# A change to a kernel

A Trainium2 kernel in raw Bass. Each change is traced through the code before it is run; then its result is given, and at the end why.

## The inputs

From the reference program:

~~~python
D_MODEL = 2048
BATCH = 1
SEQ = 128
DEPTH = 2
DEC_BATCH = 1
DEC_SEQ = 128
PAST_LEN = 128
GRID_W = 64
HEAD_DIM = 128
N_HEADS_A = D_MODEL // (2 * HEAD_DIM)
N_HEADS_B = D_MODEL // (2 * HEAD_DIM)
N_KV_B = max(1, N_HEADS_B // 4)
G_B = N_HEADS_B // N_KV_B
NA_ROWS = 8
NA_COLS = 16
WIN_B = 128
BLK = 128
D_RNN = D_MODEL
N_RG_BLOCKS = 16
RG_BLOCK = D_RNN // N_RG_BLOCKS
CONV_W = 4
CONV_PAD_L = 2
RG_C = 8.0
D_FF = 4 * D_MODEL
ROPE_BASE = 10000.0
EPS = 1e-6
NEG = -1e30
N_ATT_LAYERS = (DEPTH + 1) // 2
N_REC_LAYERS = DEPTH // 2
QA_W = N_HEADS_A * HEAD_DIM
QB_W = N_HEADS_B * HEAD_DIM
KVB_W = N_KV_B * HEAD_DIM
D_ATT_IN = 3 * QA_W + QB_W + 2 * KVB_W
D_ATT_OUT = QA_W + QB_W
kernel_name = "hybrid_diffusion_na_swa_rglru_step"
~~~

The reference program's inputs, by name, type and shape:

~~~text
x_prompt: float32 [1, 128, 2048]
x_sample: float32 [1, 128, 2048]
c: float32 [1, 2048]
cache_a_k: float32 [1, 1, 128, 8, 128]
cache_a_v: float32 [1, 1, 128, 8, 128]
cache_b_k: float32 [1, 1, 128, 2, 128]
cache_b_v: float32 [1, 1, 128, 2, 128]
state_rg_fwd: float32 [1, 1, 2048]
state_rg_bwd: float32 [1, 1, 2048]
c_ctx: float32 [2048]
w_ada: float32 [2, 2048, 12288]
b_ada: float32 [2, 12288]
g_pre_mix: float32 [2, 2048]
g_post_mix: float32 [2, 2048]
g_pre_ffn: float32 [2, 2048]
g_post_ffn: float32 [2, 2048]
w_att_in: float32 [1, 2048, 4608]
w_att_out: float32 [1, 2048, 2048]
sink_b: float32 [1, 2, 4]
rpb_a: float32 [1, 8, 15, 31]
w_rec_in: float32 [1, 2048, 4096]
conv_w: float32 [1, 4, 2048]
conv_b: float32 [1, 2048]
w_rg_a: float32 [1, 2, 16, 128, 128]
b_rg_a: float32 [1, 2, 2048]
w_rg_x: float32 [1, 2, 16, 128, 128]
b_rg_x: float32 [1, 2, 2048]
rg_lambda: float32 [1, 2, 2048]
w_rec_out: float32 [1, 2048, 2048]
w_ff1: float32 [2, 2048, 8192]
w_ff2: float32 [2, 8192, 2048]
~~~

## The kernel

This version passes the check below. Parts that the changes do not touch are left out, as marked.

~~~python
import concourse.bass as bass
from concourse import mybir
from contextlib import ExitStack
D = 2048
T = 128
NG = 2
P = 128
KC = D // P
FF = 4 * D
HD = 128
NA = 8
NKV = 2
QKV_W = 3 * NA * HD + NA * HD + 2 * NKV * HD
QA0, KA0, VA0, QB0, KB0, VB0 = 0, 1024, 2048, 3072, 4096, 4352
GRID_W = 64
# ... lines 16 to 18 left out
BLK = 512
QKV_BLOCKS = QKV_W // BLK
TILE = 4
NRAW = 4
NSPLIT = 4
GELU_C = 0.7978845608028654
class Sweep:
    def __init__(self, name, mode, weight, col0, n, tiles, out, blocks=None):
        self.name, self.mode, self.weight, self.col0, self.n, self.tiles, self.out, self.blocks = \
            name, mode, weight, col0, n, tiles, out, blocks
        self.deep = blocks is not None
        if self.deep:
            self.order = [(at, t) for t in range(tiles) for at in range(n)]
        elif out == "op":
            self.order = [(at, t) for t in range(tiles) for at in (0, 1)] + [(2, 0)]
            self.order += [(2 + k, t - k) for t in range(1, tiles) for k in range(2)] + [(3, tiles - 1)]
        else:
            self.order = [(at, t) for at in range(n) for t in range(tiles)]
        self.taken = 0
class Tile4:
    def __init__(self, kind, p, **of):
        self.kind, self.p = kind, p
        self.s, self.at, self.t, self.m, self.sum = (of.get(k) for k in ("s", "at", "t", "m", "sum"))
        self.b, self.a = of.get("b"), of.get("a")
        if kind == "M":
# ... lines 44 to 51 stand in the diff
ADA += [(1, b, "cols") for b in range(17, 20)]
ADA += [(1, b, "gate") for b in range(20, 24)]
ATT_ADA = (12, 13, 14, 15)
NORM_FILL = {"ff1_0": 20, "rec_in_a": 37, "ff1_1": 44}
FF1_ADA, FF1_DIRECT = (7, 10, 13, 16, 24, 27, 30, 33, 41, 44, 47, 50), (20, 37, 54)
LAST_DIRECT = (20, 37)
FF2_ADA = (0, 2, 4, 6, 9, 13, 17, 21, 26, 30, 34, 38, 43, 44, 45, 46, 47, 49, 51, 53)
FF2_DIRECT = (7, 24, 41, 58)
def layout(n, ada, direct):
    order = ""
    for m in range(n):
        order += "A" * list(ada).count(m) + "M" + "D" * (m in direct)
    return order
# ... lines 65 to 73 stand in the diff
    ("rec_in_a", "rec_in_a", "MAAAAMAAMAMAM" + "AM" * 8 + "MMM"),
    ("rec_in_b", "rec_in_b", "M" + "AM" * 12 + "MMM"),
    ("rec_out", "rec_out", "M" * 16),
    ("ff1_1", "ff1_1", "MAAAAMAAMAMAM" + layout(64, (), LAST_DIRECT)[5:]),
    ("ff2_1", "ff2_1", "M" * 64),
]
def plan(w):
    S = {s.name: s for s in (
        Sweep("att_in", "token", w["att_in"], 0, 9, 4, "qkv", blocks=(6, 7, 8, 0, 2, 4, 1, 3, 5)),
        Sweep("att_out", "token", w["att_out"], 0, 4, 4, "op"),
        Sweep("ff1_0", "feature", w["ff1_0"], 0, 16, 4, "hidden"),
        Sweep("ff2_0", "token", w["ff2_0"], 0, 4, 16, "op"),
        Sweep("rec_in_a", "feature", w["rec_in"], 0, 4, 4, "xr"),
        Sweep("rec_in_b", "feature", w["rec_in"], 4, 4, 4, "gr"),
        Sweep("rec_out", "token", w["rec_out"], 0, 4, 4, "op"),
        Sweep("ff1_1", "feature", w["ff1_1"], 0, 16, 4, "hidden"),
        Sweep("ff2_1", "token", w["ff2_1"], 0, 4, 16, "op"),
    )}
    seq, secs = [], {}
    m = ada = token = feature = 0
    for name, sweep, order in SECTIONS:
        tiles = []
        for kind in order:
            if kind == "A":
                tiles.append(Tile4("A", len(seq), b=ada // TILE, a=ada % TILE))
                ada += 1
            elif kind == "D":
                assert ada % TILE == 0
                tiles.append(Tile4("D", None, b=ada // TILE))
                ada += TILE
                continue
            else:
# ... lines 106 to 110 left out
                tiles.append(T4)
# ... lines 112 to 114 left out
                elif T4.end and s.mode == "token":
                    token += 1
                elif T4.end:
                    feature += 1
            seq.append(tiles[-1])
        secs[name] = tiles
    assert all(s.taken == s.n * s.tiles for s in S.values()) and ada == TILE * len(ADA)
    return S, secs, seq
def hybrid_step(nc, A, out):
# ... lines 124 to 130 left out
    W = {
        "att_in": tiles_of(A["w_att_in"][0]), "att_out": tiles_of(A["w_att_out"][0]),
        "rec_in": tiles_of(A["w_rec_in"][0]), "rec_out": tiles_of(A["w_rec_out"][0]),
        "ff1_0": tiles_of(A["w_ff1"][0]), "ff1_1": tiles_of(A["w_ff1"][1]),
        "ff2_0": tiles_of(A["w_ff2"][0]), "ff2_1": tiles_of(A["w_ff2"][1]),
# ... lines 136 to 139 left out
    with ctx:
# ... lines 141 to 149 left out
        gate = sb("gate", [P, NG, D])
        R = sb("R", [P, 16384])
        cond = sb("cond", [P, KC, 32])
        ada_sum = sb("ada_sum", [P, BLK])
        ada_rows = sb("ada_rows", [P, BLK], fp32r)
        bias_rows = sb("bias_rows", [P, BLK])
        gain_rows = sb("gain_rows", [P, BLK])
        ada_cols = sb("ada_cols", [P, 2, KC, NG])
        ident = sb("ident", [P, P])
        flip = sb("flip", [P, P])
        sel = sb("sel", [P, 4])
        sel_r = sb("sel_r", [P, 2], fp32r)
        sel_half = sel[:, 0:2]
        vec_a = sb("vec_a", [P, 96])
        vec_r = sb("vec_r", [P, 13 * KC])
        window = sb("window", [P, T])
        rope_cos = sb("rope_cos", [P, 64])
        rope_sin = sb("rope_sin", [P, 64])
        rpb = sb("rpb", [P, 4, T])
        th_a = rpb[:, :, :].rearrange("p (d h) t -> p d (h t)", d=2)
# ... lines 170 to 175 stand in the diff
            "hidden_tail": tuple(R[:, o:o + 1024].rearrange("p (a n) -> p a n", a=2) for o in (14336, 15360)),
            "gate": tuple(gate[:, g, 1024:2048].rearrange("p (a n) -> p a n", a=2) for g in range(NG)),
            "hidden_head": tuple(R[:, o:o + 1024].rearrange("p (a n) -> p a n", a=2) for o in (0, 1024)),
        }
        qkv = R[:, 0:NG * QKV_W].rearrange("p (g n) -> p g n", g=NG)
        o = NG * QKV_W
        ctx_k = R[:, o:o + 1280].rearrange("p (h d) -> p h d", d=HD)
        ctx_v = R[:, o + 1280:o + 2560].rearrange("p (h d) -> p h d", d=HD)
        o += 2560
        q_t = R[:, o:o + 1024].rearrange("p (g h t) -> p g h t", g=NG, h=4)
        k_t = R[:, o + 1024:o + 2048].rearrange("p (g h t) -> p g h t", g=NG, h=4)
        rpb_far = R[:, o + 2048:o + 2560].rearrange("p (h t) -> p h t", h=4)
        biases = (rpb, rpb_far)
        prob_s = R[:, o + 2560:o + 3584].rearrange("p (h t) -> p h t", h=4)
        prob_p = R[:, o + 3584:o + 4096].rearrange("p (h t) -> p h t", h=4)
        pc_t = R[:, o + 4096:o + 4608].rearrange("p (h t) -> p h t", h=4)
        rope_a = R[:, o + 4096:o + 4352].rearrange("p (h a f) -> p h a f", h=4, a=2)
        rope_b = R[:, o + 4352:o + 4608].rearrange("p (h a f) -> p h a f", h=4, a=2)
        xc = R[:, 0:4096].rearrange("p (c g t) -> p c g t", g=NG, t=T)
        gr = R[:, 4096:8192].rearrange("p (c t) -> p c t", t=NG * T)
        w_rg = R[:, 8192:9216].rearrange("p (s k j) -> p s k j", s=2, k=4)
        xr = R[:, 9216:10240].rearrange("p (c g t) -> p c g t", c=4, g=NG)
        gel = R[:, 9216:10240].rearrange("p (c n) -> p c n", c=4)
        decay = R[:, 10240:12288].rearrange("p (c d n) -> p c d n", c=4, d=2)
        drive = R[:, 12288:14336].rearrange("p (c d n) -> p c d n", c=4, d=2)
        root = R[:, 14336:16384].rearrange("p (c d n) -> p c d n", c=4, d=2)
        diag = R[:, 0:256].rearrange("p (g t) -> p g t", g=NG)
        h_mod = R[:, 256:1280].rearrange("p (s c g t) -> p s c g t", s=2, c=2, g=NG)
        diag_first = R[:, 11776:12032].rearrange("p (g t) -> p g t", g=NG)
        h_first = R[:, 12032:13056].rearrange("p (s c g t) -> p s c g t", s=2, c=2, g=NG)
        junk = R[:, 4096:8192].rearrange("p (a n) -> p a n", a=4)
        stage = R[:, 2048:2048 + 3 * P].rearrange("p (a k) -> p a k", a=3)
        lam_t = R[:, 3072:3072 + 6 * 2 * KC].rearrange("p (a k) -> p a k", a=6)
        silu_t = R[:, 3584:3584 + 2 * NG * KC].rearrange("p (a k) -> p a k", a=2)
# ... lines 210 to 222 left out
        ps = [ctx.enter_context(nc.psum_tensor(f"bank{i}", [P, BLK], fp32)) for i in range(8)]
# ... lines 224 to 243 left out
        ada_fin = sem("ada_fin")
# ... lines 245 to 313 left out
        ACT_READS, DVE_READS, BANK_OF, BANK_FREED = [], [], [], {}
        act_n = dve_n = 0
        held = {}
        for T4 in (T4 for T4 in ms if T4.end):
# ... lines 318 to 334 left out
        def ada_index(layer, col):
            return [x[:2] for x in ADA].index((layer, col))
        ADA_AT = {}
        for T4 in SEQ:
            if T4.kind == "A" and T4.a == TILE - 1 and T4.b >= 2 and T4.b not in ATT_ADA:
                after = [x.m for x in SEQ[T4.p:] if x.kind == "M"]
                ADA_AT[after[0]] = T4.b
        PIECE_AT, DIRECT, PIECE_BLOCK = {}, {}, []
        for name, tiles in SEC.items():
            for k, T4 in enumerate(tiles):
                if T4.kind == "D":
                    last = max(x.m for x in tiles[:k] if x.kind == "M")
                    for i in range(KC):
                        assert last - KC + 1 + i not in PIECE_AT
                        PIECE_AT[last - KC + 1 + i] = (T4.b, i, len(PIECE_AT))
                    DIRECT[T4.b] = name, len(PIECE_AT)
                    PIECE_BLOCK += [T4.b] * KC
                    assert last + 2 not in ADA_AT
                    ADA_AT[last + 2] = T4.b
        for name, b in NORM_FILL.items():
            m = next(T4.m for T4 in SEC[name] if T4.kind == "M")
            for at in [at for at, done in ADA_AT.items() if done in (b, b + 1)]:
                del ADA_AT[at]
            ADA_AT[m + 3], ADA_AT[m + 4] = b, b + 1
        first = next(T4.m for T4 in SEC["att_out"] if T4.kind == "M")
        ADA_AT[first + 4] = ADA_AT.pop(first + 2)
        assert sorted(list(ADA_AT.values()) + list(ATT_ADA)) == list(range(2, len(ADA)))
        def gates_to(b):
            return sum(x[2] == "gate" for x in ADA[:b])
# ... lines 364 to 369 stand in the diff
        def ada_rows_of(b):
            return 32 * NG if b in DIRECT else P
        def m0(section):
            return next(T4.m for T4 in SEC[section] if T4.kind == "M")
        def sum_at(section, blk):
            return next(T4.sum for T4 in SEC[section] if T4.kind == "M" and T4.blk == blk)
        RG_GATES_AT, RG_TANHS_AT, RG_DRIVE_AT, RG_SCAN_AT = (0, 2, 3, 5), (2, 3, 5, 7), (3, 4, 6, 7), (0, 1, 3, 5)
        NORM_BANKS = (6, 7, 5)
        PIECES = [(g, c, c + 1024) for g in range(NG) for c in (0, 1024)]
        LAST_PIECES = PIECES[:2] + [(1, c, c + BLK) for c in range(0, D, BLK)]
        PROB_BANKS = ((0, 1, 2), (0, 1, 2), (0, 1, 2), (5, 6, 7))
        VALUE_BANKS = ((3, 2), (3, 2), (3, 2), (5, 6))
        NORM_BEFORE = ("att_in_0", "ff1_0", "rec_in_a", "ff1_1")
        NORM_ADA = {0: 8, 1: 20, 2: 28, 3: 44}
        def RES_RSTD(n, g):
            return 3 * n - 1 + g
        def NORM_RSTD(n):
            return 3 * n + 1
# ... lines 388 to 401 left out
        def _(sp):
            def transfer(T4):
                if T4.kind == "M":
                    w, col = T4.s.weight[T4.t], (T4.s.col0 + T4.blk) * BLK
                else:
                    layer, block_col, _ = ADA[T4.b]
                    w, col = W_ada[layer][T4.a], block_col * BLK
                for q in range(2):
                    if T4.p >= NRAW:
                        old = SEQ[T4.p - NRAW]
                        if old.kind == "M":
                            sp.wait_ge(lo_ready, 2 * old.m + q + 1)
                        elif q == 0:
                            sp.wait_ge(ada_used, TILE * old.b + old.a + 1)
                    sp.dma_start(raw[:, T4.p % NRAW, 2 * q:2 * q + 2, :], w[:, 2 * q:2 * q + 2, col:col + BLK])\
                        .then_inc(raw_landed[T4.p % NRAW][q], 16)
            def piece(b, i, n):
                layer, col, _ = ADA[b]
                if i < 2:
                    if DIRECT[b][0] == "ff1_0":
# ... lines 422 to 430 stand in the diff
                sp.dma_start(DIRECT_IN[direct_home(b)][1][:, i % 2, :], W_ada[layer][i // TILE][:, i % TILE, col * BLK:(col + 1) * BLK])\
                    .then_inc(piece_landed[i % 2], 16)
            pieces_with = {ms[m - 2].p + NRAW: PIECE_AT[m] for m in PIECE_AT}
            assert len(pieces_with) == len(PIECE_AT)
            sp.dma_start(stage[0:96, 0, :], A["vectors"][0:96, :]).then_inc(vec_a_landed, 16)
            sp.dma_start(ident[:, :], A["ident"]).then_inc(id_landed, 16)
            sp.dma_start(sel[:, :], A["sel"]).then_inc(id_landed, 16)
            for T4 in SEQ:
                transfer(T4)
                if T4.p in pieces_with:
                    piece(*pieces_with[T4.p])
            for k, (g, c0, c1) in enumerate(LAST_PIECES):
                sp.wait_ge(x_ready, 12 + k + 1)
                sp.dma_start(out["y_prompt" if g == 0 else "y_sample"][0][:, c0:c1], x[:, g, c0:c1]).then_inc(y_stored, 16)
            sp.wait_ge(y_stored, 16 * len(LAST_PIECES))
        @block.gpsimd
        def _(pool):
            def ada_loads(b):
                layer, col, kind = ADA[b]
                if b > 0:
                    pool.wait_ge(ada_freed, b)
                src = A["b_ada"][layer:layer + 1, col * BLK:(col + 1) * BLK]
                pool.dma_start(bias_rows[0:2 * NG, :], src.broadcast_to([2 * NG, BLK])).then_inc(bias_landed, 16)
                if kind == "gate":
                    name, at = ("g_post_ffn", col - 20) if col >= 20 else ("g_post_mix", col - 8)
                    pool.wait_ge(ada_fin, b)
# ... lines 457 to 480 left out
            def load_rpb(quad):
                to = biases[quad]
                for r in range(2):
                    for rk in range(2):
# ... lines 485 to 487 left out
                        pool.dma_start(to[GRID_W * r:GRID_W * (r + 1), :, GRID_W * rk:GRID_W * (rk + 1)], src)\
# ... lines 489 to 507 left out
            ada_loads_of("att_out")
# ... lines 509 to 512 left out
            ada_loads_of("ff2_0")
# ... lines 514 to 536 left out
            pool.wait_ge(stored, 16 * 6)
        @block.tensor
        def _(pe):
            ada_done = set()
            def ada_tile(T4):
                if T4.p in ada_done:
                    return
                ada_done.add(T4.p)
                pe.wait_ge(*landed(T4, 0))
                if T4.a == 0 and T4.b - 1 in ATT_ADA:
                    pe.wait_ge(ada_fin, T4.b)
                elif T4.a == 0 and T4.b > 0:
                    pe.wait_ge(ada_freed, T4.b)
                for j in range(TILE):
                    if j == 2:
                        pe.wait_ge(*landed(T4, 1))
                    mm = nc.tensor.matmul(ps[4][32 * j:32 * j + 32, :], cond[:, TILE * T4.a + j, :],
                                          raw[:, T4.p % NRAW, j, :], start=(T4.a == 0), stop=(T4.a == TILE - 1))
# ... lines 555 to 564 stand in the diff
                for T4 in [T4 for T4 in SEC[section] if T4.kind == "A"][n0:n1]:
                    ada_tile(T4)
            def opening(n, section):
                norm_fill(section, 0, TILE)
                if n == 3:
                    pe.wait_ge(state_rows_ready, 1)
                turn_normed(n, 0, 3)
                norm_fill(section, TILE, TILE + 2)
            def ada_end(b):
                if ADA[b][2] == "cols":
                    pe.wait_ge(ada_freed, b + 1)
                else:
                    pe.wait_ge(ada_row, gates_to(b) + 1)
                if b > 0:
                    pe.wait_ge(ada_fin, b)
                rows = ada_rows_of(b)
                if ADA[b][2] == "cols":
                    to = ps[4 if b in ATT_ADA else 5]
                    for m in range(BLK // P):
                        mm = nc.tensor.matmul(to[:, NG * m:NG * m + NG], ada_sum[0:rows, m * P:(m + 1) * P],
                                              sel_half[0:rows, :], start=True, stop=True)
                else:
                    for g in range(NG):
                        mm = nc.tensor.matmul(ps[5 + g][:, :], sel_r[0:rows, g:g + 1].broadcast_to([rows, P]),
                                              ada_rows[0:rows, :], start=True, stop=True)
                mm.then_inc(ada_small, 1)
            def token_half(bank, h, g, hh, begin, end):
                for k in range(2):
# ... lines 593 to 598 left out
                    mm = nc.tensor.matmul(o, lo, w_hi[:, h, k, :], start=False, stop=(end and k == 1))
                return mm
            def feature_half(h, m, hh, begin, end):
                for k in range(2):
# ... lines 603 to 605 left out
                    mm = nc.tensor.matmul(ps[m][:, 0:NG * T], w_lo[:, h, k, m * P:(m + 1) * P],
                                          xt[:, c, 0:NG * T], start=False, stop=(end and k == 1))
                return mm
            def rg_gates(it, j):
# ... lines 610 to 612 left out
                if n == 0:
                    pe.wait_ge(ada_fin, ada_index(1, 11) + 1)
                else:
                    pe.wait_ge(gates_read, n)
                for k in range(4):
                    at = (k % 2) * NG * T
                    mm = nc.tensor.matmul(ps[6 + k // 2][:, at:at + NG * T], w_rg[:, j % 2, k, :],
                                          xc[:, bass.ds(n, 1), :, :].rearrange("p o g t -> p (o g) t"), start=True, stop=True)
                mm.then_inc(gates_done, 1)
            def main_tile(T4):
                s, k = T4.s, T4.sum
                lanes = NG if s.mode == "token" else BLK // P
                whole = s.deep or T4.t < s.tiles - 1
# ... lines 626 to 633 left out
                for q in range(2):
# ... lines 635 to 643 left out
                    if whole:
                        for lane in range(lanes):
                            mm = half(lane, q, s.deep and q == 1)
                            if s.deep and q == 1 and lane == 0:
                                mm.then_inc(g0_done, 1)
                        mm.then_inc(half_used, 1)
                if not whole:
                    for lane in range(lanes):
                        for q in range(2):
                            mm = half(lane, q, q == 1)
                            if lane == lanes - 1:
                                mm.then_inc(half_used, 1)
                            elif q == 1:
                                mm.then_inc(g0_done if s.mode == "token" else chunk_done, 1)
            def last_tiles(pair):
                for g in range(NG):
                    for T4 in pair:
                        for q in range(2):
# ... lines 662 to 664 left out
                            mm = token_half(BANK_OF[T4.sum], h % NSPLIT, g, hh, False, T4 is pair[1] and q == 1)
                            if g == 1:
                                mm.then_inc(half_used, 1)
                    if g == 0:
                        mm.then_inc(g0_done, 1)
            def section(name):
                last = [T4 for T4 in SEC[name] if T4.kind == "M"][-2:]
                for T4 in SEC[name]:
# ... lines 673 to 683 left out
                    if name == "att_out" and T4.at == 0 and T4.t == 0:
                        pe.wait_ge(heads_ready, 3)
                    if name == "att_out" and T4.at == 1 and T4.t == 0:
                        ada_tile(att_tiles[18])
                        att_turn_probs(3)
                    if name == "att_out" and T4.at == 0 and T4.t == 1:
                        ada_tile(att_tiles[19])
                        att_values(3)
                    if T4.m in ADA_AT:
                        b = ADA_AT[T4.m]
                        if name in ("att_in_1", "att_in_2") and ADA[b][2] == "gate":
                            pe.wait_ge(mod_ready, 2 * int(name[-1]) + 4)
                        if name == "att_in_3":
# ... lines 697 to 699 left out
                    if name in ("att_in_0", "att_in_1", "att_in_2") and T4.at == 6:
                        turn_first(int(name[-1]) + 1)
                    if name == "att_in_3" and T4.at < 3:
# ... lines 703 to 708 left out
            def turn_first(q):
                pe.wait_ge(diag_ready, 1)
                for j in range(2 * q, 2 * q + 2):
                    if j == 4:
                        pe.wait_ge(mod_ready, 4)
                    elif j == 6:
                        pe.wait_ge(ada_fin, ada_index(0, 8) + 1)
                    elif j >= 2:
                        pe.wait_ge(mod_ready, j - 1)
                    for c in range(2):
                        for g in range(NG):
                            at = (c * NG + g) * T
                            mm = nc.tensor.matmul(ps[6 + j % 2][:, at:at + T], x[:, g, (2 * j + c) * P:(2 * j + c + 1) * P],
                                                  diag_first[:, g, :], start=True, stop=True)
                    mm.then_inc(turned, 1)
            def turn_normed(n, j0, j1):
                pe.wait_ge(diag_ready, n + 1)
                for j in range(j0, j1):
                    if j == 2:
                        pe.wait_ge(ada_fin, NORM_ADA[n])
                    if j >= 3:
                        pe.wait_ge(mod_ready, n * KC // 2 + j - 2)
                    for c in range(2):
                        for g in range(NG):
                            at = (c * NG + g) * T
                            mm = nc.tensor.matmul(ps[NORM_BANKS[j % 3]][:, at:at + T], x[:, g, (2 * j + c) * P:(2 * j + c + 1) * P],
                                                  diag[:, g, :], start=True, stop=True)
                    mm.then_inc(turned, 1)
            def turn_ctx_k(bank, h0, n):
                for j in range(n):
                    mm = nc.tensor.transpose(ps[bank][:, j * T:(j + 1) * T], ctx_k[:, h0 + j, :], ident[:, :])
                return mm
            def turn_bias(bank, quad):
                return nc.tensor.matmul(ps[bank][:, :], flip[:, :], biases[quad][:, :, :], start=True, stop=True)
            def att_prepare(step):
                if step == 0:
                    pe.wait_ge(ada_fin, ada_index(0, 9) + 1)
                    pe.wait_ge(mod_ready, KC // 2)
                    pe.wait_ge(cache_landed, 16 * 4)
                    turn_ctx_k(6, 0, 4)
                    turn_ctx_k(7, 4, 4).then_inc(ctx_turned, 1)
                elif step == 1:
                    pe.wait_ge(ctx_copied, 1)
                    pe.wait_ge(const_landed, 16 * 5)
                    pe.wait_ge(rpb_landed, 16 * 8)
                    turn_ctx_k(6, NA, NKV)
                    turn_bias(7, 0).then_inc(ctx_turned, 1)
                else:
                    pe.wait_ge(ctx_copied, 2)
                    turn_bias(6, 1).then_inc(ctx_turned, 1)
            def att_turn(i):
                _, q0, k0, _, h0, nk = heads_of(i)
                if i == 0:
                    pe.wait_ge(out_read_dve, QKV_DONE)
                if i >= 2:
                    pe.wait_ge(heads_ready, i - 1)
                    pe.wait_ge(roped, 3)
                for g in range(NG):
                    for j in range(4):
                        nc.tensor.transpose(ps[g][:, j * T:(j + 1) * T], qkv[:, g, q0 + j * HD:q0 + (j + 1) * HD], ident[:, :])
                for j in range(nk):
                    for g in range(NG):
                        o = ps[2 + g][:, j * T:(j + 1) * T]
                        mm = nc.tensor.transpose(o, qkv[:, g, k0 + j * HD:k0 + (j + 1) * HD], ident[:, :])
                mm.then_inc(qk_turned, 1)
            def att_scores(i):
# ... lines 775 to 777 left out
                for j in range(4):
                    kj = j if near else 0
                    for bank, g, keys in ((5, 0, k_t[:, 0, kj, :]), (6, 1, k_t[:, 1, kj, :]), (7, 1, ctx_k[:, h0 + kj, :])):
                        mm = nc.tensor.matmul(ps[bank][:, j * T:(j + 1) * T], q_t[:, g, j, :], keys, start=True, stop=True)
                mm.then_inc(scores_done, 1)
            def att_turn_probs(i):
                own_p, own_s, context = (ps[b] for b in PROB_BANKS[i])
                pe.wait_ge(probs_ready, i + 1)
                for j in range(4):
                    nc.tensor.transpose(own_p[:, j * T:(j + 1) * T], prob_p[:, j, :], ident[:, :])
                    nc.tensor.transpose(own_s[:, j * T:(j + 1) * T], prob_s[:, j, 0:T], ident[:, :])
                    mm = nc.tensor.transpose(context[:, j * T:(j + 1) * T], prob_s[:, j, T:2 * T], ident[:, :])
                mm.then_inc(probs_turned, 1)
            def att_values(i):
# ... lines 792 to 795 left out
                for j in range(nk):
                    n = 4 * T // nk
                    cols = slice(j * n, (j + 1) * n)
                    keys = slice(q0 + j * n, q0 + (j + 1) * n)
                    vj = slice(v0 + j * HD, v0 + (j + 1) * HD)
                    nc.tensor.matmul(ps[own][:, cols], qkv[:, 0, vj], qkv[:, 0, keys], start=True, stop=True)
                    nc.tensor.matmul(ps[lat][:, cols], qkv[:, 1, vj], qkv[:, 1, keys], start=True, stop=False)
                    mm = nc.tensor.matmul(ps[lat][:, cols], ctx_v[:, h0 + j, :],
                                          pc_t[:, j * (4 // nk):(j + 1) * (4 // nk), :], start=False, stop=True)
                mm.then_inc(pv_done, 1)
            for s in S.values():
                s.xt_ready = None
            S["att_in"].xt_ready = (xt_ready, 0, 1)
            S["att_out"].xt_ready = (heads_ready, 0, 2)
# ... lines 810 to 834 left out
            att_tiles = [T4 for T4 in SEC["att_out"] if T4.kind == "A"]
# ... lines 836 to 860 left out
            section("att_out")
            opening(1, "ff1_0")
            section("ff1_0")
            section("ff2_0")
# ... lines 865 to 872 left out
        def _(act):
            split_done = set()
            def split(m, q):
# ... lines 876 to 881 left out
                if T4.s.tiles == 16:
# ... lines 883 to 887 left out
                if T4.s.tiles == 16 and T4.blk % 2 == 0:
# ... lines 889 to 892 left out
            def split_early(name, h0, h1):
                for h in range(h0, h1):
                    split(m0(name) + h // 2, h % 2)
# ... lines 896 to 936 left out
            def rg_tanhs(it, j):
                n = 4 * it + j
                steps.n, steps.ahead = 0, n * 2
# ... lines 940 to 942 left out
                for d in range(2):
                    cols = [vec_r[:, bass.ds(base + d * KC + n, 1)] for base in (B_A, LAM, B_X)]
                    fast = decay_cols[:, bass.ds(d * KC + n, 1)]
                    steps(nc.scalar.activation(th_a[:, d, :], ps[6][:, d * NG * T:(d + 1) * NG * T],
                                               ACT.Tanh, scale=0.5, bias=cols[0]))
                    nc.scalar.activation(root[:, j, d, :], th_a[:, d, :], ACT.Tanh, scale=cols[1], bias=cols[1])
                    nc.scalar.activation(decay[:, j, d, :], th_a[:, d, :], ACT.Exp, scale=fast, bias=fast)
                    e = nc.scalar.activation(drive[:, j, d, :], ps[7][:, d * NG * T:(d + 1) * NG * T],
                                             ACT.Tanh, scale=0.5, bias=cols[2])
# ... lines 952 to 974 left out
            def section(name):
                for T4 in SEC[name]:
# ... lines 977 to 980 left out
                    for q in range(2):
                        hh = 2 * T4.t + q
                        split(m, q)
                        if q == 1 and name in ("att_in_0", "att_in_1", "att_in_2") and T4.at == 8:
# ... lines 985 to 988 left out
                        if q == 1 and name == "att_in_3" and T4.at in (1, 2):
# ... lines 990 to 1074 left out
            steps = Steps(act, act_step)
            hidden0 = {"ff2_0": 0, "ff2_1": 4 * FF // BLK}
# ... lines 1077 to 1086 left out
            flush("att_in_3")
# ... lines 1088 to 1091 left out
            for i in range(4):
                if i == 3:
                    split_early("att_out", 4, 6)
# ... lines 1095 to 1097 left out
                else:
                    split_early("att_out", 6, 8)
# ... lines 1100 to 1102 left out
                if i < 2:
                    att_copy_qk(i + 2)
                    split_early("att_out", 2 * i, 2 * i + 2)
            section("att_out")
            closing("att_out", 1, "ff1_0")
            norm(1, "ff1_0", 4)
            section("ff1_0")
            section("ff2_0")
            closing("ff2_0", 2, "rec_in_a")
# ... lines 1112 to 1133 left out
        def _(dve):
            steps = Steps(dve, dve_step)
            V = nc.vector
            split_done = set()
            def split(m, q):
# ... lines 1139 to 1145 left out
                if T4.s.tiles == 16 and T4.blk % 2 == 0:
# ... lines 1147 to 1151 left out
            def split_early(name, h0, h1):
                for h in range(h0, h1):
                    split(m0(name) + h // 2, h % 2)
            def token_out(T4, g):
# ... lines 1156 to 1167 left out
                elif not s.deep:
                    dve.wait_ge(out_read_act, ACT_READS[k] + g + 1)
                    dst = gate[:, g, T4.blk * BLK:(T4.blk + 1) * BLK]
# ... lines 1171 to 1183 left out
            def out(T4):
                if T4.s.mode == "token":
                    if T4.s.out == "op":
                        dve.wait_ge(ada_fin, gate_of(T4))
# ... lines 1188 to 1192 left out
            def direct_product(b, i, n, g):
                sums, pieces = DIRECT_IN[direct_home(b)]
                if g == 0:
# ... lines 1196 to 1198 left out
                    elif n:
# ... lines 1200 to 1221 left out
            def ada_rows_out(b):
                if b not in NORM_FILL.values():
                    ada_sum_out(b)
                if ADA[b][2] == "gate":
                    ada_split(b)
            def ada_store(b):
                layer, col, kind = ADA[b]
                dve.wait_ge(ada_small, b + 1)
                if kind == "cols":
                    at = (col - 12 if col >= 12 else col) * 4 * NG
                    flat = rope_sin if layer == 1 and col >= 12 else ada_cols[:, :, :, :].rearrange("p a c g -> p (a c g)")
                    V.tensor_copy(flat[:, at:at + 4 * NG], ps[4 if b in ATT_ADA else 5][:, 0:4 * NG]).then_inc(ada_fin, 1)
                else:
                    at = (col - 20 if col >= 20 else col - 8) * BLK
                    dve.wait_ge(gain_landed, 16 * (gates_to(b) + 1))
                    for g in range(NG):
                        e = V.tensor_tensor(gate[:, g, at:at + BLK], ps[5 + g][:, :], gain_rows[:, :], ALU.mult)
                    e.then_inc(ada_fin, 1)
            out_done = set()
            def section(name):
                for T4 in SEC[name]:
# ... lines 1243 to 1246 left out
                    for q in range(2):
                        hh = 2 * T4.t + q
                        split(m, q)
                        if q == 1 and name in ("att_in_0", "att_in_1", "att_in_2") and T4.at == 8:
# ... lines 1251 to 1256 left out
                            V.tensor_copy(state_rows, ps[6][0:2 * KC, 0:P]).then_inc(state_rows_ready, 1)
                        if q == 1 and name == "att_in_3" and T4.at in (2, 3):
                            add_window(T4.at - 2)
                        if q == 1 and name == "att_in_3" and 4 <= T4.at < 7:
                            rope(T4.at - 4)
                        if ms[m - T4.t - 1].s.out == "xr" and T4.s.mode == "feature" and hh == 3:
                            convolve(ms[m - T4.t - 1].blk)
                        if s.out == "gr":
                            if T4.blk > 0 and hh in RG_SCAN_AT:
                                rg_scan(T4.blk - 1, RG_SCAN_AT.index(hh))
                            if hh in RG_DRIVE_AT:
                                rg_drive(T4.blk, RG_DRIVE_AT.index(hh))
                            if T4.blk > 0 and hh == 3:
                                gelu_arguments(T4.blk - 1)
                            if T4.blk > 0 and hh == 6:
                                outputs(T4.blk - 1)
                        if m in PIECE_AT:
                            direct_product(*PIECE_AT[m], q)
                    if m in ADA_AT:
                        ada_rows_out(ADA_AT[m])
                    if m - 1 in ADA_AT:
# ... lines 1278 to 1284 stand in the diff
                out(T4)
                out_done.add(T4.m)
            def mean_of(sums, gs):
                steps(V.tensor_reduce(mean[:, gs], sums[:, gs, :], AX, ALU.add))
                V.tensor_scalar(mean[:, gs], mean[:, gs], 1.0 / D, EPS, ALU.mult, ALU.add).then_inc(mean_ready, 1)
            def token_mean(name, g):
                T4 = [x for x in SEC[name] if x.kind == "M"][-1]
                out_done.add(T4.m)
                dve.wait_ge(ada_fin, gate_of(T4))
                token_out(T4, g)
                mean_of(ssq, slice(g, g + 1))
            def residual(n, g, pieces):
                dve.wait_ge(out_read_dve, DVE_READS[sum_at(OP_SECTIONS[n - 1], 3)] + g + 1)
                dve.wait_ge(rstd_ready, RES_RSTD(n, g))
                for g_, c0, c1 in pieces:
                    if g_ == g:
                        V.scalar_tensor_tensor(out=x[:, g, c0:c1], in0=gate[:, g, c0:c1], scalar=rstd[:, g:g + 1],
                                               in1=x[:, g, c0:c1], op0=ALU.mult, op1=ALU.add).then_inc(x_ready, 1)
# ... lines 1303 to 1312 left out
            def norm_scale(n, ahead, h):
# ... lines 1314 to 1318 left out
                to = diag_first if n == 0 else diag
                for g in range(NG):
                    e = V.tensor_scalar(to[:, g, :], ident[:, :], rstd[:, g:g + 1], None, ALU.mult)
                e.then_inc(diag_ready, 1)
            def norm(n, gain, ahead, h0):
                cols = ada_last if n == 3 else ada_cols
                dve.wait_ge(ada_fin, NORM_ADA[n])
                steps(V.scalar_tensor_tensor(out=gs, in0=cols[:, 1], scalar=1.0,
# ... lines 1327 to 1333 left out
                for j in range(KC // 2):
# ... lines 1335 to 1337 left out
                    for c in range(2):
                        for g in range(NG):
                            at = (c * NG + g) * T
                            e = V.tensor_scalar(h_mod[:, j % 2, c, g, :], ps[NORM_BANKS[j % 3]][:, at:at + T],
                                                gs[:, 2 * j + c, g:g + 1], cols[:, 0, 2 * j + c, g:g + 1],
# ... lines 1343 to 1349 left out
            def norm_first(q):
                cs = slice(4 * q, 4 * q + 4)
                dve.wait_ge(ada_fin, ada_index(0, 4 + q) + 1)
                steps(V.scalar_tensor_tensor(out=gs[:, cs], in0=ada_cols[:, 1, cs], scalar=1.0,
# ... lines 1354 to 1377 left out
            def rope(n):
                c0, c1 = ((QB0, QB0 + BLK), (QB0 + BLK, KB0), (KB0, VB0))[n]
                dve.wait_ge(out_read_dve, DVE_READS[ms[m0("att_in_3") + n].sum] + NG)
# ... lines 1381 to 1386 left out
                steps(V.tensor_tensor(rope_b[:, 0:h], x1, sin, ALU.mult))
                V.tensor_tensor(x1, x1, cos, ALU.mult)
                steps(V.tensor_tensor(x2, x2, cos, ALU.mult))
# ... lines 1390 to 1397 left out
            def att_max(i):
# ... lines 1399 to 1406 left out
                steps(V.tensor_reduce(mx[:, 1, :], prob_s, AX, ALU.max))
                if not near:
                    sinks = sink[:, 4 * (i - 2):4 * (i - 1)].unsqueeze(1).broadcast_to([P, NG, 4])
                    steps(V.tensor_tensor(mx, mx, sinks, ALU.max))
                    steps(V.tensor_tensor(sink_e, sinks, mx, ALU.subtract))
                V.tensor_scalar(mx, mx, -1.0, None, ALU.mult).then_inc(max_ready, 1)
            def att_norm(i):
                dve.wait_ge(exp_done, i + 1)
                if i >= 2:
                    steps(V.tensor_tensor(den, den, sink_e, ALU.add))
                steps(V.reciprocal(den, den))
# ... lines 1418 to 1432 left out
            def decay_rates():
# ... lines 1434 to 1439 left out
                steps(V.tensor_scalar(L[2], L[1], 2.0, None, ALU.add))
                steps(V.reciprocal(L[2], L[2]))
                steps(V.tensor_tensor(L[2], L[1], L[2], ALU.mult))
                steps(V.tensor_tensor(L[3], L[2], L[2], ALU.mult))
                steps(V.tensor_scalar(L[4], L[3], 1.0 / 17, None, ALU.mult))
                for k in range(15, 1, -2):
                    steps(V.scalar_tensor_tensor(out=L[4], in0=L[4], scalar=1.0 / k, in1=L[3], op0=ALU.add, op1=ALU.mult))
                steps(V.scalar_tensor_tensor(out=L[4], in0=L[4], scalar=1.0, in1=L[2], op0=ALU.add, op1=ALU.mult))
                steps(V.tensor_scalar(L[5], lam, -1.0, 0.0, ALU.mult, ALU.max))
                steps(V.scalar_tensor_tensor(out=L[5], in0=L[4], scalar=2.0, in1=L[5], op0=ALU.mult, op1=ALU.add))
# ... lines 1450 to 1501 left out
            def gelu_arguments(blk):
                dve.wait_ge(gelu_square, blk + 1)
                V.scalar_tensor_tensor(out=gel, in0=gel, scalar=GELU_C, in1=gr[:, bass.ds(4 * blk, 4), :],
                                       op0=ALU.add, op1=ALU.mult).then_inc(gelu_arg, 1)
            def outputs(blk):
                dve.wait_ge(gelu_tanh, blk + 1)
                V.scalar_tensor_tensor(out=gel, in0=gel, scalar=1.0, in1=gr[:, bass.ds(4 * blk, 4), :],
                                       op0=ALU.add, op1=ALU.mult).then_inc(gelu_ready, 1)
                dve.wait_ge(gelu_ready, blk + 1)
                dve.wait_ge(scanned, 4 * blk + 4)
                y = xc[:, bass.ds(4 * blk, 4)].rearrange("p c g t -> p c (g t)")
                V.scalar_tensor_tensor(out=y, in0=gel, scalar=0.25, in1=y, op0=ALU.mult, op1=ALU.mult)\
                    .then_inc(y_ready, 1)
            def y_rest(p0, p1):
                for pair in range(p0, p1):
                    dve.wait_ge(y_hi, pair + 1)
                    V.tensor_tensor(xt[:, 2 * pair:2 * pair + 2, NG * T:2 * NG * T],
# ... lines 1519 to 1524 stand in the diff
            V.memset(ssq_x, 0.0).then_inc(cleared, 1)
            dve.wait_ge(vec_turned, 1)
            V.tensor_copy(vec_a[:, :], ps[5][:, 0:96]).then_inc(vec_ready, 1)
            dve.wait_ge(cond_tanh, 1)
            steps(V.scalar_tensor_tensor(out=silu_t[:, 1, :], in0=silu_t[:, 0, :], scalar=1.0, in1=vec_a[:, 0:2 * KC],
                                         op0=ALU.add, op1=ALU.mult))
            for part in range(2):
                e = V.tensor_scalar(cond[:, :, part * NG:(part + 1) * NG].rearrange("p c g -> p g c"),
                                    silu_t[:, 1, :].rearrange("p (g c) -> p g c", g=NG), 0.5, None, ALU.mult)
            e.then_inc(cond_ready, 1)
            dve.wait_ge(id_landed, 32)
            steps(V.tensor_copy(sel_r[:, :], sel[:, 0:2]))
            V.tensor_scalar(sel_half, sel_half, 0.5, None, ALU.mult).then_inc(sel_ready, 1)
            dve.wait_ge(vec_turned, 2)
# ... lines 1539 to 1544 stand in the diff
            ada_rows_out(1)
            ada_store(1)
            norm_first(0)
            for q in range(4):
                section(f"att_in_{q}")
            flush("att_in_3")
            att_copy_qk(0)
            ada_rows_out(ATT_ADA[0])
            ada_store(ATT_ADA[0])
            att_max(0)
            att_copy_qk(1)
            att_norm(0)
            for i in range(4):
                if i < 3:
                    ada_rows_out(ATT_ADA[i + 1])
                else:
                    split_early("att_out", 4, 6)
                att_copy_probs(i)
                if i < 3:
                    ada_store(ATT_ADA[i + 1])
                    att_max(i + 1)
                else:
                    split_early("att_out", 6, 8)
                att_heads(i)
                if i < 2:
                    att_copy_qk(i + 2)
                if i < 3:
                    att_norm(i + 1)
# ... lines 1573 to 1581 stand in the diff
            closing("ff2_0", 2, "rec_in_a", 3 * KC)
            section("rec_in_a")
            section("rec_in_b")
            split_early("rec_out", 0, 2)
            flush("rec_in_b")
            y_rest(0, 2)
            split_early("rec_out", 2, 3)
            rg_scan(3, 0)
            split_early("rec_out", 3, 4)
            y_rest(2, 4)
            rg_scan(3, 1)
            gelu_arguments(3)
            split_early("rec_out", 4, 5)
            rg_scan(3, 2)
            split_early("rec_out", 5, 6)
            y_rest(4, 6)
            rg_scan(3, 3)
            split_early("rec_out", 6, 7)
# ... lines 1600 to 1616 left out
def tables(np):
# ... lines 1618 to 1625 left out
    col = t % GRID_W
    start = np.clip(col - 8, 0, GRID_W - 16)[:, None]
    window = np.where((col[None, :] >= start) & (col[None, :] < start + 16), 0.0, -1e30).astype(np.float32)
# ... lines 1629 to 1653 left out
~~~

## The check

Each version is built for the chip and then run in the instruction-level simulator with its race detector on. The run must end, and the outputs must be finite and agree with the reference within bounds. A version can fail by a data race, a semaphore race, a deadlock, NaN or inf, wrong values, a read of memory that it has not written, or a refusal by the build. The simulator fills memory that was never written with NaN and refuses most reads of bytes that still belong to an earlier tile.

## Change 1, to the kernel above

~~~diff
--- before.py
+++ after.py
@@ -44,8 +44,9 @@
             self.blk = self.s.blocks[self.at] if self.s.deep else self.at
             self.begin = self.s.deep or self.t == 0
             self.end = self.s.deep or self.t == self.s.tiles - 1
-ADA = [(0, b, "cols") for b in (0, 4, 1, 5, 2, 6)] + [(0, 8, "gate"), (0, 3, "cols"), (0, 7, "cols")]
-ADA += [(0, b, "gate") for b in range(9, 12)] + [(0, b, "cols") for b in range(12, 20)]
+ADA = [(0, b, "cols") for b in (0, 4, 1, 5, 2, 6)] + [(0, 8, "gate")]
+ADA += [(0, b, "cols") for b in (12, 3, 7)] + [(0, 9, "gate")] + [(0, b, "cols") for b in range(13, 19)]
+ADA += [(0, 10, "gate"), (0, 11, "gate"), (0, 19, "cols")]
 ADA += [(1, b, "cols") for b in range(8)] + [(0, b, "gate") for b in range(20, 22)]
 ADA += [(1, b, "cols") for b in range(12, 16)] + [(0, b, "gate") for b in range(22, 24)]
 ADA += [(1, 16, "cols")] + [(1, b, "gate") for b in range(8, 12)]
@@ -65,9 +66,9 @@
 SECTIONS = [
     ("start", None, "A" * 8),
     ("att_in_0", "att_in", "MAMAMAAMAMAAMAMMM"),
-    ("att_in_1", "att_in", "MAAMAAMAMAAMAMAAMAMAM"),
-    ("att_in_2", "att_in", "MAAMAAMAMAAMAMAAMAMAM"),
-    ("att_in_3", "att_in", "MAMAMAAMAMAAMAMMM"),
+    ("att_in_1", "att_in", "MAAMAAMAMAAMAMAAMAMAMD"),
+    ("att_in_2", "att_in", "MMAMAMAAMAAMAAMMM"),
+    ("att_in_3", "att_in", "MAMAMAMAMMMDMM"),
     ("att_out", "att_out", "A" * 12 + "MAAM" + "A" * 6 + "MMM" + "AAMAMAM" * 3 + "MM"),
     ("ff1_0", "ff1_0", "MAAAAMAAMAMAM" + layout(64, FF1_ADA, FF1_DIRECT)[5:]),
     ("ff2_0", "ff2_0", layout(64, FF2_ADA, FF2_DIRECT)),
@@ -170,6 +171,7 @@
         small = sb("small", [P, 82])
         ada_last = rope_sin[:, :].rearrange("p (a c g) -> p a c g", a=2, g=NG)
         pick = window[:, 0:NG * 32].rearrange("p (g k) -> p g k", g=NG)
+        pick_att = R[:, 14336:14336 + NG * 32].rearrange("p (g k) -> p g k", g=NG)
         decay_cols = vec_a[:, 0:2 * KC]
         hidden = R[:, :].rearrange("p (c t) -> p c t", t=NG * T)
         DIRECT_IN = {
@@ -364,6 +366,8 @@
         def last_direct(section):
             return max(b for b in DIRECT if DIRECT[b][0] == section)
         def direct_home(b):
+            if DIRECT[b][0] in ("att_in_1", "att_in_3"):
+                return "gate"
             if DIRECT[b][0] != "ff2_0":
                 return "hidden_tail"
             return "hidden_head" if b == last_direct("ff2_0") else "gate"
@@ -422,9 +426,9 @@
                         sp.wait_ge(pv_done, 4)
                     elif DIRECT[b][0] == "ff1_1":
                         sp.wait_ge(scanned, KC)
-                    elif direct_home(b) == "gate":
+                    elif DIRECT[b][0] == "ff2_0" and direct_home(b) == "gate":
                         sp.wait_ge(x_ready, 4)
-                    else:
+                    elif DIRECT[b][0] == "ff2_0":
                         sp.wait_ge(lo_ready, 2 * (m0("ff2_0") + 33) + 2)
                 if n >= 2:
                     sp.wait_ge(piece_used, n - 1)
@@ -555,10 +559,11 @@
                 mm.then_inc(ada_used, 1)
             def ada_direct(b):
                 direct_sums = DIRECT_IN[direct_home(b)][0]
+                lanes = pick_att if DIRECT[b][0] in ("att_in_1", "att_in_3") else pick
                 pe.wait_ge(piece_used, DIRECT[b][1])
                 pe.wait_ge(ada_freed, b)
                 for g in range(NG):
-                    mm = nc.tensor.matmul(ps[4][32 * g:32 * g + 32, :], pick[:, g, :], direct_sums[:, g, :],
+                    mm = nc.tensor.matmul(ps[4][32 * g:32 * g + 32, :], lanes[:, g, :], direct_sums[:, g, :],
                                           start=True, stop=True)
                 mm.then_inc(ada_used, TILE)
             def norm_fill(section, n0, n1):
@@ -1278,7 +1283,7 @@
                         ada_store(ADA_AT[m - 1])
             def gate_of(T4):
                 layer = 0 if T4.s.name in ("att_out", "ff2_0") else 1
-                col = 11 if T4.s.tiles == 4 else 20 + T4.blk
+                col = (8 if T4.s.tiles == 4 else 20) + T4.blk
                 return ada_index(layer, col) + 1
             def flush(name):
                 T4 = [x for x in SEC[name] if x.kind == "M"][-1]
@@ -1519,6 +1524,10 @@
                                     xc[:, 2 * pair:2 * pair + 2].rearrange("p c g t -> p c (g t)"),
                                     xt[:, 2 * pair:2 * pair + 2, 0:NG * T].bitcast(fp32), ALU.subtract).then_inc(y_split, 1)
             OP_SECTIONS = ("att_out", "ff2_0", "rec_out", "ff2_1")
+            def picks(to):
+                steps(V.memset(to[:, :, :], 0.0))
+                for g in range(NG):
+                    V.memset(to[:, g, g:NG + g + 1:NG], 1.0)
             V.memset(bias_rows[:, :], 0.0)
             V.memset(half_neg, -0.5)
             steps(V.memset(cond[:, :, :], 0.0))
@@ -1539,6 +1548,7 @@
             V.tensor_copy(vec_r[:, :], ps[6][:, 0:208]).then_inc(vec_ready, 1)
             dve.wait_ge(vec_ready, 2)
             decay_rates()
+            picks(pick_att)
             ada_rows_out(0)
             norm_scale(0, None, 0)
             ada_store(0)
@@ -1573,9 +1583,7 @@
                 if i < 2:
                     split_early("att_out", 2 * i, 2 * i + 2)
             section("att_out")
-            steps(V.memset(pick[:, :, :], 0.0))
-            for g in range(NG):
-                V.memset(pick[:, g, g:NG + g + 1:NG], 1.0)
+            picks(pick)
             closing("att_out", 1, "ff1_0", 4 * KC)
             section("ff1_0")
             section("ff2_0")
~~~

### Trace

1. The hunks in order:
 - ADA is reordered: list positions, `ada_index` values, `ada_fin` targets.
 - SECTIONS: new tile orders for att_in_1, 2 and 3, with two "D" (direct) blocks.
 - `pick_att` names R columns 14336:14400.
 - `direct_home` sends the new D blocks to "gate" (gate columns 1024:2048).
 - `piece` on SP: the waits before the first two pieces are narrowed by section.
 - `ada_direct`: PE reads `pick_att` or `pick`, writes ps[4].
 - `gate_of`: the column now depends on `blk`.
 - `picks(to)` is a helper, called for `pick_att` early and for `pick` after att_out.

2. ADA positions. 0 to 5 are cols 0, 4, 1, 5, 2, 6; 6 is gate 8; 7 is cols 12; 8 and 9 are cols 3 and 7; 10 is gate 9; 11 to 16 are cols 13 to 18; 17 and 18 are gates 10 and 11; 19 is cols 19. Positions 20 onward are unchanged. `ATT_ADA` (12 to 15) now names cols 14 to 17, all "cols", so `ps[4 if b in ATT_ADA else 5]` remains meaningful.

3. Does cols 12 overwrite live modulation? `at = (col - 12 ...) * 4 * NG` gives flat 0:8 of `ada_cols`, the slot of cols 0. `norm_first(0)` stands before `section("att_in_0")` in the same DVE stream, and block 7 is stored much later. Cols 13 takes 8:16, after `norm_first(1)` at att_in_0, at 8. On the DVE side this closes by stream position and by `ada_store`'s wait on `ada_small`, which PE raises behind its wait on `ada_freed`.

4. Tile counts. start has 8 A (b 0, 1). att_in_0 has 8 A (b 2, 3), m 0 to 8. att_in_1 has 12 A (b 4, 5, 6) and D for b 7, m 9 to 17. att_in_2 has 8 A (b 8, 9), m 18 to 26. att_in_3 has 4 A (b 10), seven M (27 to 33), D for b 11, then m 34 and 35. att_out has 12 + 2 + 6 + 12 = 32 A, b 12 to 19. Totals match the old 48 tiles before att_out, and each att_in section has nine M. `ada % TILE == 0` holds at both D.

5. PIECE_AT. The first D has last = 17, so pieces sit at m 2 to 17. The second has last = 33, so m 18 to 33. They do not meet, and the assertion passes. The first piece is issued at `ms[0].p + NRAW` = 8 + 4 = 12, inside SEQ.

6. ADA_AT. From A tiles: 3→2, 6→3, 11→4, 14→5, 17→6, 22→8, 24→9, 31→10. From D: 19→7 and 35→11. No key collides. For att_out, b 16 completes before m 38, so `ADA_AT.pop(first + 2)` with first = 36 finds its key. The build-time assertions printed are satisfied.

7. Is `pick_att` live when used? R 14336:14400 is the head of `prob_s`, which spans 14336 to 15360. qkv ends at 9216, and `h_first` at 13056. The writer is `picks(pick_att)` before `ada_rows_out(0)`, with `steps` between its first memset and the strided ones. Its last reader is `ada_direct(11)`, whose ps[4] sums DVE needs in `ada_rows_out(11)`, before attention. The operands are SBUF fp32 as with `pick`. The `"gate"` home occupies columns 1024:2048; gates 8 and 9 are written to columns 0:1024, and gates 10 and 11 only at positions 17 and 18. No overlap appears here.

8. `gate_of` for att_out: blk 0 to 3 give `ada_index` 6, 10, 17, 18, plus one. Each is no later than the product that needs it. It closes on `ada_index(layer, col) + 1`.

9. Who stores block 11, and when? The DVE section runs `if m in ADA_AT: ada_rows_out(...)` and `if m - 1 in ADA_AT: ada_store(ADA_AT[m - 1])`. In this loop m is the tile's own index: `convolve(ms[m - T4.t - 1].blk)` reaches the previous sweep only so. Before the change b 11 had key 33 (b 10 at 30), so its store fell at m 34, within att_in_3. Now its key is 35, so `ada_store(11)` falls at m 36, the first tile of `section("att_out")`.

10. DVE between m 35 and m 36 runs `flush("att_in_3")`, which is `out(T4)` and `out_done.add`, then `att_copy_qk(0)`, `ada_rows_out(ATT_ADA[0])` and `ada_store(ATT_ADA[0])`. The last is `ada_store(12)`, which begins `dve.wait_ge(ada_small, b + 1)`, that is 13. Stores 0 to 10 have raised `ada_fin` to 11 at most, one increment each.

11. Can `ada_small` reach 13? The printed increment is at the end of `ada_end`, one per block, so the thirteenth needs `ada_end(12)`. That contains `pe.wait_ge(ada_fin, b)`, here `ada_fin >= 12`. The twelfth increment comes from `ada_store(11)`, behind the waiting `ada_store(12)` in the same DVE stream. PE waits for DVE and DVE for PE. PE's call of `ada_end(12)` is in left-out lines, but its inner wait is printed, and no order of calls supplies thirteen increments without it.

12. Does something stop even earlier? `att_prepare(0)` has `pe.wait_ge(ada_fin, ada_index(0, 9) + 1)`. The target was 10 and is now 11, since gate 9 moved to position 10. The old block 9 finished at m 26 and was stored at 27. The new block 10 finishes its A tiles only before m 31, is ended on PE at m 31 and stored on DVE at m 32. The hook `if name == "att_in_3" and T4.at < 3:` covers m 27 to 29; its body is left out. If that body calls `att_prepare`, PE waits at m 27 for an increment that needs its own `ada_end(10)` at m 31, and it stops there. This rests on an unseen call, so it only moves the stopping point.

13. Remaining place, the ps[4] handover for direct blocks: `ada_direct(7)` waits `piece_used >= 16` and `ada_freed >= 7`, and both can be met. `ada_rows_of` gives 64 rows for b 7 and 11, matching the two 32-row matmuls. This part closes.

14. Ranking. The cycle of steps 9 to 11 is certain on every schedule: `ada_store(12)` needs `ada_end(12)`, which needs `ada_store(11)`, placed after it. The possible earlier stop in step 12 is of the same kind. No race or unwritten read was established before them. The forecast is a deadlock around the end of att_in_3 or the start of attention.

Verdict before the run: it deadlocks (chance of passing: 4 in 100).

### Result

The version deadlocked.

~~~text
DeadlockException: Deadlock detected!
simulate(): machine quiescent with 8 timeline(s) still parked — deadlock:
  Core 0: DVE waits for ACT, ACT waits for PE, PE waits for DVE.
  Core 0: DVE is stuck at I-18875 (TensorTensor, kernel.py:1155): hi_ready (Sem108) is 58 and must be >= 59. ACT I-15366 (Activation, kernel.py:896) would add 1, but comes 3 instructions after I-15362, where ACT is stuck; 653 more instructions would add to it.
  Core 0: ACT is stuck at I-15362 (Activation, kernel.py:1043): ctx_turned (Sem159) is 0 and must be >= 1. PE I-3666 (Matmult, kernel.py:744) would add 1, but comes 8 instructions after I-3658, where PE is stuck; 2 more instructions would add to it.
  Core 0: PE is stuck at I-3658 (EventSemaphore, just before kernel.py:744): ada_fin (Sem128) is 10 and must be >= 11. DVE I-18965 (TensorTensor, kernel.py:1243) would add 1, but comes 56 instructions after I-18875, where DVE is stuck; 37 more instructions would add to it.
  Core 0: PL is stuck at I-2349 (DMACopy, kernel.py:457): ada_freed (Sem124) is 10 and must be >= 11. DVE I-18933 (TensorTensor, kernel.py:1219) would add 1, but comes 36 instructions after I-18875, where DVE is stuck; 37 more instructions would add to it.
  Core 0: SP is stuck at I-338 (DMACopy, kernel.py:420): ada_used (Sem111) is 40 and must be >= 41. PE I-3673 (Matmult, kernel.py:557) would add 1, but comes 13 instructions after I-3658, where PE is stuck; 121 more instructions would add to it.
~~~

## Trying a fix

Step 12 found it: PE is stuck in `att_prepare(0)` at `ada_fin` 10, needing 11, before its own `ada_end(10)`. Banks 6 and 7 need only gate 8 stored, with `mod_ready` 8. Steps 9 to 11 give the second cycle, so block 11 is stored before block 12.

~~~diff
--- before.py
+++ after.py
@@ -748,5 +748,5 @@
             def att_prepare(step):
                 if step == 0:
-                    pe.wait_ge(ada_fin, ada_index(0, 9) + 1)
+                    pe.wait_ge(ada_fin, ada_index(0, 8) + 1)
                     pe.wait_ge(mod_ready, KC // 2)
                     pe.wait_ge(cache_landed, 16 * 4)
@@ -1280,5 +1280,5 @@
                     if m in ADA_AT:
                         ada_rows_out(ADA_AT[m])
-                    if m - 1 in ADA_AT:
+                    if m - 1 in ADA_AT and m != m0("att_out"):
                         ada_store(ADA_AT[m - 1])
             def gate_of(T4):
@@ -1559,4 +1559,5 @@
                 section(f"att_in_{q}")
             flush("att_in_3")
+            ada_store(ADA_AT[m0("att_out") - 1])
             att_copy_qk(0)
             ada_rows_out(ATT_ADA[0])
~~~

`att_prepare(0)` no longer waits for a later block: gate 8 is stored at m 18, and `mod_ready` 8 covers the turned columns. Block 11 is stored once, after its rows at m 35 and before the attention copies, so `ada_fin` reaches 12 for `ada_end(12)`. The count of stores is unchanged. The main risk is left-out waits around gate 9 at m 31, or gates 10 and 11, which now reach banks 5 and 6 inside `att_out`. Chance of passing: 66 in 100.

The patched version passed the check.

The patched version passed in the simulator and was not run on a chip. The run confirms the three hunks together; none was tried alone, and the second cycle was never reached by itself. The patch cures the fault and gives up no part of the change: the waits that remain in `att_prepare(0)` are for gate 8, `mod_ready` and `cache_landed`, and block 11 is still stored once, in list order. The forecast's risk in left-out waits did not show. What orders gate 9's write to bank 6, now at m 31, after the reads of what `att_prepare` put there stands partly in left-out lines, so only the run vouches for it.

## Why change 1 failed

An in-order engine must not wait for an increment that depends on work behind that wait in its own stream. The rule comes from the code and the message. In the kernel before the change, gate 9 stood at position 9 and was stored at m 27, on nothing that PE does after the wait. The same rule needs the stores of one stream to stand in list order, since `ada_end(b)` waits for `ada_fin` at b; before the change block 11 was stored at m 34, ahead of block 12. A chip would hang as well.

The trace in hindsight. The forecast of a deadlock was right, but step 12, which met the real cause, was ranked below steps 9 to 11, which describe a later cycle. Step 12 rested on a left-out hook body; the message settles that doubt.

Step 14 is false where it forecasts "a deadlock around the end of att_in_3 or the start of attention": PE stopped before block 10's first tile, at about m 27, and DVE at m 29.

The cycle of steps 9 to 11 recounts correctly: key 35, store at m 36, 13 increments needed and 12 required inside `ada_end(12)`. No run reached it; the patched version removes it by storing block 11 after `flush("att_in_3")` and before `att_copy_qk(0)`.

To carry over. When a list of work blocks is reordered, recompute every wait target derived from a position in it, and check that the block now named is produced before the waiting point on each engine; then, where a semaphore's count stands for a position in the list, check that the stores that raise it still run in list order.
